# A change to a kernel

A Trainium2 kernel in Tile. Each change is traced through the code before it is run; then its result is given, and at the end why.

## The inputs

From the reference program:

~~~python
D_MODEL = 1024
BATCH = 1
SEQ = 256
DEPTH = 1
MIX_DIM = D_MODEL
HEAD_DIM = 64
ATTN_DIM = MIX_DIM // 2
N_ATTN_HEADS = ATTN_DIM // HEAD_DIM
POOL_DIM = MIX_DIM - ATTN_DIM
POOL_WINDOWS = (2, 4, 8, 16)
N_POOL_GROUPS = len(POOL_WINDOWS)
POOL_GROUP_DIM = POOL_DIM // N_POOL_GROUPS
Q_BLOCK = 128
IN_DIM = POOL_DIM + 3 * ATTN_DIM + N_ATTN_HEADS
N_EXPERT_GROUPS = 4
EXPERTS_PER_GROUP = 8
TOP_K = 2
D_EXPERT = D_MODEL // 2
PLE_DIM = 256
EPS = 1e-6
kernel_name = "hybrid_pool_fox_hmoe_ple"
_drawn_inputs = setup_inputs
def setup_inputs(seed: int = 0) -> dict:
    key = jax.random.key(seed)
    ks = jax.random.split(key, 24)
    L, D, H = DEPTH, D_MODEL, N_ATTN_HEADS
    G, E, F = N_EXPERT_GROUPS, EXPERTS_PER_GROUP, D_EXPERT
    nrm = lambda k, shape, fan_in: jax.random.normal(k, shape, jnp.float32) * (fan_in ** -0.5)
    gain = lambda k, shape: 1.0 + 0.02 * jax.random.normal(k, shape, jnp.float32)
    return {
        "x": jax.random.normal(ks[0], (BATCH, SEQ, D), jnp.float32),
        "p": jax.random.normal(ks[1], (L, BATCH, SEQ, PLE_DIM), jnp.float32),
        "g_mix": gain(ks[2], (L, D)),
        "w_in": nrm(ks[3], (L, D, IN_DIM), D),
        "b_f": jnp.linspace(1.0, 4.0, H, dtype=jnp.float32)[None, :] + 0.1 * jax.random.normal(ks[4], (L, H), jnp.float32),
        "w_pool": nrm(ks[5], (L, N_POOL_GROUPS, POOL_GROUP_DIM, POOL_GROUP_DIM), POOL_GROUP_DIM),
        "s_pool": gain(ks[6], (L, POOL_DIM)),
        "w_out": nrm(ks[7], (L, MIX_DIM, D), MIX_DIM),
        "g_ffn": gain(ks[8], (L, D)),
        "w_grp": nrm(ks[9], (L, D, G), D),
        "b_grp": 0.01 * jax.random.normal(ks[10], (L, G), jnp.float32),
        "w_rt": nrm(ks[11], (L, D, G * E), D),
        "b_rt": 0.01 * jax.random.normal(ks[12], (L, G * E), jnp.float32),
        "w_e_gate": nrm(ks[13], (L, G, E, D, F), D),
        "w_e_up": nrm(ks[14], (L, G, E, D, F), D),
        "w_e_down": nrm(ks[15], (L, G, E, F, D), F),
        "g_ple": gain(ks[16], (L, D)),
        "w_ple_gate": nrm(ks[17], (L, D, D), D),
        "w_ple_proj": nrm(ks[18], (L, PLE_DIM, D), PLE_DIM),
        "g_final": gain(ks[19], (D,)),
    }
def setup_inputs(seed=0):
    import zlib
    import numpy as np
    out = dict(_drawn_inputs(seed))
    spreads = {}
    factors = {'s_pool': 2.706,
     'b_grp': 8.0,
     'b_rt': 17.559,
     'g_ple': 64.0,
     'g_final': 8.009,
     'g_ffn': 3.869}
    for name, (base, spread) in spreads.items():
        noise = np.random.default_rng([zlib.crc32(name.encode()), seed]).standard_normal(out[name].shape)
        drawn = base * np.exp(spread * noise) if base else spread * noise
        out[name] = __import__('jax').numpy.asarray(drawn.astype(out[name].dtype))
    for name, factor in factors.items():
        out[name] = (out[name] * factor).astype(out[name].dtype)
    return out
~~~

## The kernel

This version passes the check below. Parts that the changes do not touch are left out, as marked.

~~~python
from contextlib import ExitStack
import concourse.bass as bass
import concourse.tile as tile
from concourse import mybir
from concourse.masks import make_identity
from concourse._compat import with_exitstack
F32 = mybir.dt.float32
F32R = mybir.dt.float32r
BF = mybir.dt.bfloat16
I32 = mybir.dt.int32
U32 = mybir.dt.uint32
AF = mybir.ActivationFunctionType
# ... lines 13 to 20 left out
def layer_kernel(ctx, tc, x, p, g_mix, w_in, b_f, w_pool, s_pool, w_out, g_ffn, w_grp, b_grp,
# ... lines 22 to 27 left out
    const = ctx.enter_context(tc.tile_pool(name="const", bufs=1))
    big = ctx.enter_context(tc.tile_pool(name="big", bufs=1))
    wk = ctx.enter_context(tc.tile_pool(name="wk", bufs=1))
    st = ctx.enter_context(tc.tile_pool(name="st", bufs=1))
    psA = ctx.enter_context(tc.tile_pool(name="psA", bufs=2, space=PSUM))
    psB = ctx.enter_context(tc.tile_pool(name="psB", bufs=4, space=PSUM))
    def acc(name):
        return psA.tile([128, 512], F32, tag="acc", name=name)
    def tb_(name):
# ... lines 37 to 40 left out
        return big.tile([128, 2048], dt, tag=f"R{i}", name=name)
    def halves(ids, name, rows):
        ts = [big.tile([128, 1024], F32, tag=f"R{i}", name=f"{name}{z}")
              .rearrange("p (k c) -> p k c", k=rows // 2) for z, i in enumerate(ids)]
        return ts, lambda r: ts[r // (rows // 2)][:, r % (rows // 2), :]
    def quarter(i, name, dt=F32):
        return big.tile([128, 1024], dt, tag=f"Q{i}", name=name)
# ... lines 48 to 57 left out
    w_v = [t for kh in range(2) for t in halves((f"{8 + kh}a", f"{8 + kh}b"), f"w_v{kh}", 4)[0]]
    def load_v(k2):
        nc.sync.dma_start(w_v[k2], win_v[:, 2 * k2:2 * k2 + 2, 1536:2048])
# ... lines 61 to 64 left out
    for k2 in range(4):
        load_v(k2)
    wf = quarter(3, "wf")[:, 0:64].rearrange("p (k c) -> p k c", k=8)
    nc.sync.dma_start(wf, win_v[:, :, 2048:2056])
    sprow = quarter(1, "sprow")[0:4, 0:128]
    nc.sync.dma_start(sprow, s_pool[0].rearrange("(g p) -> g p", p=128))
    w_u = by_cols(10, "w_u", 0)
    rows = const.tile([1, 44], F32, name="rows")
    nc.sync.dma_start(rows[:, 0:8], b_f)
    nc.sync.dma_start(rows[:, 8:12], b_grp)
    nc.sync.dma_start(rows[:, 12:44], b_rt)
# ... lines 76 to 80 left out
    gf = const.tile([128, 8], F32, name="gf")
    nc.sync.dma_start(gf, g_ffn[0].rearrange("(p k) -> p k", k=8))
# ... lines 83 to 128 left out
    def sumsq(dst, src, name):
        junk = wk.tile([128, src.shape[1]], BF, tag="b", bufs=2, name=name)
        return nc.scalar.activation(junk, src, AF.Square, scale=D ** -0.5, accum_out=dst)
# ... lines 132 to 143 left out
    for k2 in range(4):
        pieces.append((f"v{k2}", w_v[k2]))
# ... lines 146 to 183 left out
    slot1 = const.tile([128, 32], F32, name="slot1")
    nc.gpsimd.iota(slot1, pattern=[[1, 32]], base=1, channel_multiplier=0,
# ... lines 186 to 209 left out
    def x_transposes(tb, kh):
        pt = (tb_ if kh else acc)(f"at{tb}{kh}")
        for k4 in range(4):
            nc.tensor.transpose(pt[:, k4 * 128:(k4 + 1) * 128], X[:, tb, 4 * kh + k4::8], ident)
        return pt.rearrange("p (k t) -> p k t", k=4), wk.tile([128, 4, 128], F32, tag="a", bufs=3, name=f"a32{tb}{kh}")
    def x_gain(ats, tb, kh):
        pt, a32 = ats[tb, kh]
        nc.vector.tensor_tensor(a32, pt, gm[:, 4 * kh:4 * kh + 4, None].to_broadcast([128, 4, 128]), op=ALU.mult)
    def x_split(ats, tb, kh, eng=nc.vector):
        r = (slice(None), slice(4 * kh, 4 * kh + 4), slice(tb * 128, (tb + 1) * 128))
        nc.scalar.copy(aTh[r], ats[tb, kh][1])
        eng.tensor_tensor(aTl[r], ats[tb, kh][1], aTh[r].bitcast(F32), op=ALU.subtract)
# ... lines 222 to 225 left out
    def v_step(k2, tb):
        wh, wl = ready[f"v{k2}"]
        ts = slice(tb * 128, (tb + 1) * 128)
        for kk in range(2):
            k = 2 * k2 + kk
            mm3(ps_v[tb], (aTh[:, k, ts], aTl[:, k, ts]), (wh[:, kk, :], wl[:, kk, :]), k == 0, k == 7)
    spin = tb_("spin")
    for i in range(8):
        nc.tensor.matmul(spin[:, 0:128], lhsT=ones, rhs=ones, start=True, stop=True)
    ats = {(tb, kh): x_transposes(tb, kh) for kh in range(2) for tb in range(2)}
# ... lines 236 to 256 left out
    wfs = quarter(2, "wfs", F32R)[:, 0:128].rearrange("p (k z c) -> p k z c", z=2, k=8)
# ... lines 258 to 267 left out
    for tb in range(2):
        nc.scalar.activation(V[:, tb, :], ps_v[tb], AF.Copy, scale=r1[:, tb:tb + 1])
    psf = tb_("ps_f")
# ... lines 271 to 274 left out
    psb = tb_("ps_b")
    nc.tensor.matmul(psb[:, :44], lhsT=ones[0:1, :], rhs=rows, start=True, stop=True)
    split_upto(6)
    dg = wk.tile([128, 2, 128], F32, tag="k", bufs=3, name="dg")
    for tb in range(2):
        nc.vector.tensor_scalar(dg[:, tb, :], ident, r1[:, tb:tb + 1], None, op0=ALU.mult)
    fT = wk.tile([16, T], F32, tag="k", bufs=3, name="fT")
# ... lines 282 to 295 left out
    cTh = [quarter(z, f"cTh{z}", F32R).rearrange("p (m t) -> p m t", m=4) for z in range(2)]
    cTl = [quarter(2, "cTl0", F32R).rearrange("p (m t) -> p m t", m=4)]
# ... lines 298 to 308 left out
    def pool_map(g):
        ps = bankB(f"ps_y{g}")
        nc.tensor.matmul(ps[:, :T], lhsT=wpl[:, g, :], rhs=U[:, g, :], start=True, stop=True)
        nc.scalar.activation(cTh[0][:, g, :], ps[:, :T], AF.Copy, scale=sp[:, g:g + 1])
# ... lines 313 to 315 left out
    pss = tb_("ps_s")
    nc.tensor.transpose(pss[:, 0:4], sprow, ident[0:4, 0:4])
    psr = tb_("ps_r")
    for tb in range(2):
        nc.tensor.matmul(psr[:, tb * 128:(tb + 1) * 128], lhsT=ones, rhs=dg[:, tb, :], start=True, stop=True)
    rB = wk.tile([128, T], F32, tag="k", bufs=3, name="rB")
# ... lines 322 to 327 left out
    LF = wk.tile([128, 2, 4, 32], F32, tag="k", bufs=3, name="LF")
    nc.gpsimd.memset(LF, 0.0)
    warm = st.tile([1, 1], F32, name="warm")
    psz = tb_("ps_z")
# ... lines 332 to 352 left out
    fe_b = fe[:, :, None, :].to_broadcast([128, 2, 4, 8])
    fm_b = fm[:, :, None, :].to_broadcast([128, 2, 4, 8])
# ... lines 355 to 359 left out
    psc = tb_("ps_c")
# ... lines 361 to 364 left out
    chi = wk.tile([128, T], F32R, tag="k", bufs=3, name="chi")
# ... lines 366 to 369 left out
    def bias_rows(name, tag, hi, lo, one):
        c = wk.tile([128, T], F32R, tag=tag, name=name)
# ... lines 372 to 382 left out
    def scores(hp):
        S = [acc(f"S{2 * hp + s}") for s in range(2)]
# ... lines 385 to 403 left out
        for s in range(2):
            Pm = wk.tile([128, 384], F32, tag="a", bufs=3, name=f"P{2 * hp + s}")
# ... lines 406 to 419 left out
    def p_transposes(hp, Ps):
        pts = []
        for s in range(2):
            pt = tb_(f"pt{2 * hp + s}")
            for b in range(3):
                nc.tensor.transpose(pt[:, b * 128:(b + 1) * 128], Ps[s][:, b * 128:(b + 1) * 128], ident)
            PT = wk.tile([128, 384], F32, tag="b", bufs=2, name=f"PT{2 * hp + s}")
# ... lines 427 to 429 left out
    def values(hp, pts):
        if hp == 0:
            cTl.append(big.tile([128, 1024], F32R, tag="R5b", name="cTl1").rearrange("p (m t) -> p m t", m=4))
        po = tb_(f"pv{hp}")
# ... lines 434 to 473 left out
    for h in range(2):
        nc.gpsimd.tensor_tensor(wr[:, h], wr[:, h], gfn[:, h, :, None].to_broadcast([128, 4, 36]), op=ALU.mult)
# ... lines 476 to 490 left out
    oq0 = wk.tile([128, 2, 128], F32, tag="c0", name="oq0")
    orr0 = wk.tile([128, 2, 128], F32, tag="c1", name="or0")
# ... lines 493 to 501 left out
    def half_transposes(tb, dh):
        pt = tb_(f"tt{tb}{dh}")
        for k in range(4):
            nc.tensor.transpose(pt[:, k * 128:(k + 1) * 128], chunk(tb, dh, k), ident)
        if dh == 0:
            tTs[tb] = quarter(0, f"tT{tb}").rearrange("p (h k t) -> p h k t", h=2, k=4)
        nc.scalar.copy(tTs[tb][:, dh], pt.rearrange("p (k t) -> p k t", k=4))
    def half_logits(tb, dh, ks=range(4)):
        if tb not in psls:
            psls[tb] = acc(f"ps_l{tb}")
# ... lines 512 to 516 left out
    def choose_group(tb):
# ... lines 518 to 521 left out
        nc.vector.scalar_tensor_tensor(goh[:, tb, :], L[:, tb, 0:4], gmx[:, t1], grev,
                                       op0=ALU.is_equal, op1=ALU.mult)
        nc.vector.tensor_reduce(gfi[:, t1], goh[:, tb, :], axis=AX.X, op=ALU.max)
        nc.vector.scalar_tensor_tensor(ML[:, tb, :].rearrange("p (g e) -> p g e", g=4),
                                       goh[:, tb, :, None].to_broadcast([128, 4, 8]), gfi[:, t1],
                                       L[:, tb, 4:36].rearrange("p (g e) -> p g e", g=4),
                                       op0=ALU.subtract, op1=ALU.add)
    def choose_experts(tb):
        nc.vector.max(tv[:, tb, :], ML[:, tb, :])
        nc.vector.max_index(ti[:, tb, :], tv[:, tb, :], ML[:, tb, :])
        nc.vector.tensor_tensor(oh[:, tb], ti[:, tb, 0:2, None].to_broadcast([128, 2, 32]),
                                iou[:, None, :].to_broadcast([128, 2, 32]), op=ALU.is_equal)
    def count(tb):
        pcs = pcss[tb] = acc(f"ps_cs{tb}")
# ... lines 536 to 540 left out
    def first_slots(tb):
# ... lines 542 to 546 left out
        nc.vector.tensor_tensor(e4(oq0[:, tb, :]), pcss[tb][:, 0:4, None].to_broadcast([128, 4, 32]),
                                slot1[:, None, :].to_broadcast([128, 4, 32]), op=ALU.is_equal)
        yield
        nc.vector.tensor_tensor(e4(orr0[:, tb, :]), e4(oq0[:, tb, :]),
                                selr[:, :, None].to_broadcast([128, 4, 32]), op=ALU.mult)
# ... lines 552 to 554 left out
    def first_gather(tb, ks):
        for k in ks:
            if k not in g0:
                g0[k] = tb_(f"g0{k}") if k in (4, 5) else bankB(f"g0{k}")
            nc.tensor.matmul(g0[k][:, 0:128], lhsT=X[:, tb, k::8], rhs=orr0[:, tb, :],
                             start=tb == 0, stop=tb == 1)
    def first_gain(ks):
        for k in ks:
            if k % 2:
                nc.scalar.activation(xgs[0][:, k, :], g0[k][:, 0:128], AF.Copy, scale=gf[:, k:k + 1])
            else:
                nc.vector.tensor_scalar(xgs[0][:, k, :], g0[k][:, 0:128], gf[:, k:k + 1], None, op0=ALU.mult)
# ... lines 567 to 608 left out
    xgs, sws = {}, {}
    xgs[0] = quarter(0, "xg0").rearrange("p (k s) -> p k s", k=8)
# ... lines 611 to 626 left out
    def combine_weights():
# ... lines 628 to 635 left out
        nc.vector.tensor_tensor(comb, oh[:, :, 0, :], w1[:, :, None].to_broadcast([128, 2, 32]), op=ALU.mult)
        comb2 = st.tile([128, 2, 32], F32, tag="ML", name="comb2")
        nc.vector.tensor_tensor(comb2, oh[:, :, 1, :], w2[:, :, None].to_broadcast([128, 2, 32]), op=ALU.mult)
# ... lines 639 to 641 left out
    def token_places():
        for tb in range(2):
            nc.vector.tensor_scalar(gsel[:, tb, :], goh[:, tb, :], gfi[:, tb:tb + 1], None, op0=ALU.is_equal)
        pct = tb_("ps_ct")
# ... lines 646 to 663 left out
        nc.vector.tensor_scalar(aux[:, :, :, 0], tok[:, :, None].to_broadcast([128, 2, 4]), fit, None, op0=ALU.mult)
        nc.vector.tensor_scalar(aux[:, :, :, 1], ones[:, 0:8].rearrange("p (b g) -> p b g", b=2), fit, None,
                                op0=ALU.mult)
        nc.vector.tensor_copy(aux[:, :, :, 2], r2[:, :, None].to_broadcast([128, 2, 4]))
# ... lines 668 to 674 left out
    def stream(name, src):
        i = queue.pop(0)
        rows = src.shape[1]
        if isinstance(i, tuple):
            ts, row = halves(i, name, rows)
            for z, t in enumerate(ts):
                nc.sync.dma_start(t, src[:, z * rows // 2:(z + 1) * rows // 2, :])
            return i, row
        w = region(i, name).rearrange("p (k c) -> p k c", k=rows)
# ... lines 684 to 690 left out
    def load_first(z):
        t = quarter(3 - z, f"w_first{z}").rearrange("p (k f) -> p k f", k=2)
        nc.sync.dma_start(t, wg_v[0, :, 2 * z:2 * z + 2, :])
        first[z] = t
    def load_last():
        gu, dn, used = {}, {}, []
        for j in range(2):
            e = NE - 2 + j
            for kh in range(2):
                for nm, v in (("g", wg_v), ("u", wu_v)):
                    i, gu[nm, j, kh] = stream(f"w{nm}{e}{kh}", v[e, :, 4 * kh:4 * kh + 4, :])
# ... lines 702 to 707 left out
                    dn[j, h] = lambda c, w=w: w[:, c // 2, c % 2, :]
                else:
                    dn[j, h] = stream(f"wd{e}{h}", wd_v[e, :, h])[1]
        queue.extend(used)
        return gu, dn
    def load_pair(pi):
        if pi == NE // 2 - 1:
            return load_last()
        es = (2 * pi, 2 * pi + 1)
        gu, dn, used = {}, {}, []
        for kh in range(2):
            for nm, v in (("g", wg_v), ("u", wu_v)):
                for j, e in enumerate(es):
                    if (nm, e, kh) == ("g", 0, 0):
                        load_first(0)
                        gu[nm, j, kh] = lambda r: first[r // 2][:, r % 2, :]
                        continue
                    i, gu[nm, j, kh] = stream(f"w{nm}{e}{kh}", v[e, :, 4 * kh:4 * kh + 4, :])
                    used.append(i)
                    if (nm, e, kh) == ("u", 3, 0):
                        load_first(1)
        for ch in range(2):
            for j, e in enumerate(es):
                if (e, ch) == (3, 0):
                    extra = quarter(1, "wd_extra")
                    nc.sync.dma_start(extra, wd_v[e, :, 0, 0, :])
                    i = queue.pop(0)
                    rest = big.tile([128, 1024], F32, tag=f"R{i[0]}", name="wd_rest")
                    nc.sync.dma_start(rest, wd_v[e, :, 0, 1, :])
                    dn[j, ch] = lambda r: rest if r else extra
                else:
                    i, dn[j, ch] = stream(f"wd{e}{ch}", wd_v[e, :, ch])
                used.append(i)
        if pi == 0:
            used[0:2] = [("8a", "9a"), ("8b", "9b")]
        queue.extend(used)
        return gu, dn
    Xc, auxc, rowi, smalls, ocs = {}, {}, {}, {}, {}
    def small(g):
        if g not in smalls:
            smalls[g] = st.tile([128, 9], F32, name=f"small{g}")
        return smalls[g]
    def in_group(g):
        pg_ = wk.tile([128, 2, 128], F32, tag="c0", name=f"ing{g}")
        for tb in range(2):
            nc.vector.tensor_scalar(pg_[:, tb, :], place1, place[:, tb, g:g + 1], None, op0=ALU.is_equal)
        return pg_
    def compact(g):
        pg_ = in_group(g)
        pa = tb_(f"aux{g}p")
        for tb in range(2):
            nc.tensor.matmul(pa[:, 0:19], lhsT=pg_[:, tb, :], rhs=aux[:, tb, g, :], start=tb == 0, stop=tb == 1)
        auxc[g] = st.tile([128, 19], F32, tag="auxc", bufs=2, name=f"auxc{g}")
        nc.vector.tensor_copy(auxc[g], pa[:, 0:19])
        Xc[g] = xrows[g % 2]
        for dh in range(2):
            px = tb_(f"xc{g}{dh}")
            ds = slice(dh * 512, (dh + 1) * 512)
            for tb in range(2):
                nc.tensor.matmul(px, lhsT=pg_[:, tb, :], rhs=X[:, tb, ds], start=tb == 0, stop=tb == 1)
            nc.scalar.copy(Xc[g][:, ds], px)
    def row_numbers(g):
        rowi[g] = st.tile([128, 1], I32, name=f"rowi{g}")
# ... lines 771 to 798 stand in the diff
        sws[q] = wk.tile([128, 128], F32, tag="k", bufs=3, name=f"sw{q}")
        nc.scalar.copy(sws[q], pw[:, 0:128])
    pair_w = load_pair(0)
    def gate_up(pi, kh, gu, pg):
        xg = xgs[pi // 2]
        for k in range(4 * kh, 4 * kh + 4):
            for c in range(4):
                j = c % 2
                sl = 64 * (pi % 2) + 32 * j
                nc.tensor.matmul(pg[32 * c:32 * c + 32, :], lhsT=xg[:, k, sl:sl + 32],
                                 rhs=gu["gu"[c // 2], j, kh](k % 4), start=k == 0, stop=k == 7,
                                 tile_position=(0, 32 * c))
    def hidden(pi, pg):
        act = wk.tile([128, 512], F32, tag="a", bufs=3, name=f"act{pi}")
        nc.scalar.activation(act[64:128, :], pg[0:64, :], AF.Silu)
        nc.vector.tensor_mul(act[64:128, :], act[64:128, :], pg[64:128, :])
        return act
    def hidden_transposes(pi, act):
        pa = tb_(f"pa{pi}")
        for c in range(4):
            f0 = 256 * (c // 2)
            nc.tensor.transpose(pa[:, c * 64:(c + 1) * 64], act[64:128, f0 + c % 2:f0 + 256:2],
                                ident[64:128, 64:128])
        at = wk.tile([128, 4, 64], F32, tag="b", bufs=2, name=f"at{pi}")
        nc.vector.tensor_copy(at, pa[:, :256].rearrange("p (c s) -> p c s", c=4))
        return at
    def down(pi, act, dn, between=None):
        at = hidden_transposes(pi, act)
        if between:
            between()
        pd = acc(f"pd{pi}")
        for c in range(4):
            for gI in range(4):
                j, dh = gI % 2, gI // 2
                nc.tensor.matmul(pd[32 * gI:32 * gI + 32, :], lhsT=at[:, c, 32 * j:32 * j + 32],
                                 rhs=dn[j, c // 2](c % 2)[:, dh * 512:(dh + 1) * 512],
                                 start=c == 0, stop=c == 3, tile_position=(0, 32 * gI))
        return pd
    def stack(pi, pd, ys):
        rs = slice(64 * (pi % 2), 64 * (pi % 2) + 64)
        nc.scalar.copy(ys[rs, 0:512], pd[0:64, :])
        nc.vector.tensor_copy(ys[rs, 512:1024], pd[64:128, :])
    Ys = {}
    def scatter(q, ys):
        g, last = q // 2, q == NQ - 2
        if q % 2 == 0:
            Ys[g] = [bankB(f"Y{g}{dh}") for dh in range(2)]
        for dh in range(2):
            nc.tensor.matmul(Ys[g][dh], lhsT=sws[q], rhs=ys[:, dh * 512:(dh + 1) * 512],
                             start=q % 2 == 0, stop=q % 2 == 1 or last)
    def load_embedding():
        p_in = wk.tile([128, 2, 256], F32, tag="b", bufs=2, name="p_in")
        nc.sync.dma_start(p_in, p[0, 0].rearrange("(b p) e -> p b e", p=128))
        i, wpp = stream("wpp", w_ple_proj[0].rearrange("(p k) c -> p k c", k=2))
        queue.append(i)
        return p_in, wpp
    def embedding(p_in, wpp):
        psp = tb_("ps_p")
        for k in range(2):
            for tb in range(2):
                nc.tensor.transpose(psp[:, k * 256 + tb * 128:k * 256 + (tb + 1) * 128],
                                    p_in[:, tb, k::2], ident)
        pT = wk.tile([128, 2, T], F32, tag="a", bufs=3, name="pT")
        nc.vector.tensor_copy(pT, psp.rearrange("p (k t) -> p k t", k=2))
        for i in range(4):
            ps = tb_(f"pp{i}")
            for k in range(2):
                nc.tensor.matmul(ps, lhsT=pT[:, k, (i // 2) * 128:(i // 2 + 1) * 128],
                                 rhs=wpp(k)[:, (i % 2) * 512:(i % 2 + 1) * 512], start=k == 0, stop=k == 1)
            nc.scalar.copy(PP[i // 2][:, (i % 2) * 512:(i % 2 + 1) * 512], ps)
    def load_gate():
        v = w_ple_gate[0].rearrange("(q p k) c -> q p k c", q=4, k=2)
        return [stream(f"wpg{i}", v[i])[1] for i in range(4)]
    pws = [pair_w, load_pair(1)]
    p0, p1 = queue[0:8], queue[8:20]
    queue[0:20] = p1[0:4] + p0[0:4] + p1[4:8] + p0[4:8] + p1[8:12]
    pgs0 = [acc(f"pg{pi}") for pi in range(2)]
    gate_up(0, 0, pws[0][0], pgs0[0])
    gate_up(1, 0, pws[1][0], pgs0[1])
    first_gather(1, (4, 5))
    for k in (6, 7):
        for tb in range(2):
            first_gather(tb, (k,))
    first_gain(range(4, 8))
    gate_up(0, 1, pws[0][0], pgs0[0])
    act0 = hidden(0, pgs0[0])
    combine_weights()
    token_places()
    gate_up(1, 1, pws[1][0], pgs0[1])
    pair_w = load_pair(2)
    yss = {0: quarter(3, "ys0")}
    pd = down(0, act0, pws[0][1])
    act1 = hidden(1, pgs0[1])
    stack(0, pd, yss[0])
# ... lines 893 to 907 stand in the diff
    LG = 3
    def chunk2(m):
        q, k = m // 2, m % 2
        return slice(256 * q + k, 256 * (q + 1), 2)
    def last_gain():
        nc.gpsimd.dma_start(gfB[0:1, :], g_final.rearrange("(o d) -> o d", o=1))
        pgs_ = [tb_(f"gfb{dh}") for dh in range(2)]
        for dh in range(2):
            nc.tensor.matmul(pgs_[dh], lhsT=ones[0:1, :], rhs=gfB[0:1, dh * 512:(dh + 1) * 512], start=True, stop=True)
        for dh in range(2):
            nc.scalar.activation(gfB[:, dh * 512:(dh + 1) * 512], pgs_[dh], AF.Copy, scale=RAW)
    def add_rows(g):
        for dh in range(2):
            xs = Xc[g][:, dh * 512:(dh + 1) * 512]
            nc.vector.tensor_add(xs, xs, Ys[g][dh])
    def half_norm(g):
        half_squares(g)
        half_root(g)
    def half_squares(g, dhs=range(2)):
        for dh in dhs:
            sumsq(small(g)[:, 1 + dh:2 + dh], Xc[g][:, dh * 512:(dh + 1) * 512], f"sq3{g}{dh}")
    def half_root(g):
        s = small(g)[:, 1:3]
        r3[g] = small(g)[:, 3:4]
        rsqrt(r3[g], s[:, 0:1], s[:, 1:2], f"r3s{g}", True)
    def fin_tile(g):
        if g < LG:
            return two_halves(r_ht, f"fin{g}")
        t = big.tile([128, 2048], F32, tag="X", name=f"fin{g}")
        return [t[:, 0:1024], t[:, 1024:2048]]
    fins = {}
    def turn(g, mh):
        hT = fins[g][0].rearrange("p (m t) -> p m t", m=8)
        pt = tb_(f"ht{g}{mh}")
        for m4 in range(4):
            nc.tensor.transpose(pt[:, m4 * 128:(m4 + 1) * 128], Xc[g][:, chunk2(4 * mh + m4)], ident)
        nc.vector.tensor_tensor(hT[:, 4 * mh:4 * mh + 4, :], pt.rearrange("p (m t) -> p m t", m=4),
                                gpm[:, 4 * mh:4 * mh + 4, None].to_broadcast([128, 4, 128]), op=ALU.mult)
        hTs[g] = hT
    def z_direct(g, ms):
        if g not in Z:
            Z[g] = [bankB(f"Z{g}{i}") for i in range(2)]
        for m in ms:
            for i in range(2):
                nc.tensor.matmul(Z[g][i], lhsT=hTs[g][:, m, :], rhs=wpg[m // 2](m % 2)[:, 512 * i:512 * i + 512],
                                 start=m == 0, stop=m == 7)
    def z_keep():
        for i in range(2):
            nc.scalar.copy(fins[LG][0][:, 512 * i:512 * i + 512], Z[LG][i])
    def z_again():
        Z[LG] = [bankB(f"Ze{i}") for i in range(4)]
        for i in range(4):
            nc.tensor.matmul(Z[LG][i][:, 0:256], lhsT=ident, rhs=fins[LG][0][:, 256 * i:256 * i + 256], start=True,
                             stop=False)
    def embedding_rows(g, dh):
        if dh == 0:
            ings[g] = in_group(g)
            PPc[g] = fins[g][1]
        ds = slice(dh * 512, (dh + 1) * 512)
        pp = tb_(f"ppc{g}{dh}")
        for tb in range(2):
            nc.tensor.matmul(pp, lhsT=ings[g][:, tb, :], rhs=PP[tb][:, ds], start=tb == 0, stop=tb == 1)
        nc.scalar.activation(PPc[g][:, ds], pp, AF.Copy, scale=0.5)
    def gates(g):
        c = 1024 // len(Z[g])
        for i, z in enumerate(Z[g]):
            nc.scalar.activation(fins[g][0][:, c * i:c * i + c], z[:, 0:c], AF.Tanh, scale=r3[g])
    def finish(g, o):
        sg, n = fins[g][0], len(Z[g])
        us = [slice(1024 // n * i, 1024 // n * (i + 1)) for i in range(n)]
        hs = [slice(dh * 512, (dh + 1) * 512) for dh in range(2)]
        s4, r4 = small(g)[:, 4:8], small(g)[:, 8:9]
        for i, u in enumerate(us):
# ... lines 981 to 990 stand in the diff
        nc.gpsimd.indirect_dma_start(out[0], bass.IndirectOffsetOnAxis(ap=rowi[g].bitcast(U32), axis=0), o, None,
                                     bounds_check=T - 1, oob_is_err=False)
    def dense_path():
        tD = [t.rearrange("p (k t) -> p k t", k=4) for t in two_halves(r_ht, "tD")]
        for tb in range(2):
            for kh in range(2):
                pt = tb_(f"td{tb}{kh}")
                for k4 in range(4):
                    nc.tensor.transpose(pt[:, k4 * 128:(k4 + 1) * 128], X[:, tb, 4 * kh + k4::8], ident)
                nc.vector.tensor_copy(tD[kh][:, :, tb * 128:(tb + 1) * 128],
                                      pt.rearrange("p (k t) -> p k t", k=4))
        dgd = wk.tile([128, 2, 128], F32, tag="c0", name="dgd")
        prd = tb_("prd")
        for tb in range(2):
            nc.vector.tensor_scalar(dgd[:, tb, :], ident, r2[:, tb:tb + 1], None, op0=ALU.mult)
            nc.tensor.matmul(prd[:, tb * 128:(tb + 1) * 128], lhsT=ones, rhs=dgd[:, tb, :], start=True, stop=True)
        rbd = wk.tile([128, T], F32, tag="c1", name="rbd")
        nc.vector.tensor_copy(rbd, prd[:, :T])
        for k in range(8):
            t = tD[k // 4][:, k % 4, :]
            nc.vector.scalar_tensor_tensor(t, t, gf[:, k:k + 1], rbd,
                                           op0=ALU.mult, op1=ALU.mult)
        wdd_v = w_e_down[0].rearrange("g e (c p) d -> (g e) p c d", p=128)
        wgu_v = [v[0].rearrange("g e (p k) f -> (g e) p k f", k=8) for v in (w_e_gate, w_e_up)]
        with tc.For_i(0, NE, 1) as e:
            aD = [wk.tile([128, 2, T], F32, tag="b", bufs=2, name=f"aD{z}") for z in range(2)]
            for c in range(4):
                ph = [acc(f"ph{c}{j}") for j in range(2)]
                for j in range(2):
                    wgu = quarter(1 + j, f"wgu{c}{j}").rearrange("p (k f) -> p k f", k=8)
                    nc.gpsimd.dma_start(wgu, wgu_v[j][bass.ds(e, 1), :, :, c * 128:(c + 1) * 128]
                                      .rearrange("o p k f -> p (o k) f"))
                    for k in range(8):
                        nc.tensor.matmul(ph[j][:, :T], lhsT=wgu[:, k, :], rhs=tD[k // 4][:, k % 4, :],
                                         start=k == 0, stop=k == 7)
                a = aD[c // 2][:, c % 2, :]
                nc.scalar.activation(a, ph[0][:, :T], AF.Silu)
                nc.vector.tensor_mul(a, a, ph[1][:, :T])
            cc = st.tile([128, 2], F32, tag="cc", name="cc")
            nc.vector.tensor_copy(cc, comb[:, :, bass.ds(e, 1)].rearrange("p b o -> p (b o)"))
            for dh in range(2):
                pdd = [tb_(f"pdd{dh}{tb}") for tb in range(2)]
                for c in range(4):
                    wdc = wk.tile([128, 512], F32, tag="a", bufs=3, name=f"wdc{dh}{c}")
                    nc.gpsimd.dma_start(wdc, wdd_v[bass.ds(e, 1), :, c, dh * 512:(dh + 1) * 512]
                                      .rearrange("o p d -> p (o d)"))
                    for tb in range(2):
                        nc.tensor.matmul(pdd[tb], lhsT=aD[c // 2][:, c % 2, tb * 128:(tb + 1) * 128], rhs=wdc,
                                         start=c == 0, stop=c == 3)
                for tb in range(2):
                    xs = X[:, tb, dh * 512:(dh + 1) * 512]
                    nc.vector.scalar_tensor_tensor(xs, pdd[tb], cc[:, tb:tb + 1], xs, op0=ALU.mult, op1=ALU.add)
        hD = [t.rearrange("p (m t) -> p m t", m=4) for t in two_halves(r_ht, "hD")]
        for tb in range(2):
            for mh in range(2):
                pt = tb_(f"hd{tb}{mh}")
                for m4 in range(4):
                    nc.tensor.transpose(pt[:, m4 * 128:(m4 + 1) * 128], X[:, tb, chunk2(4 * mh + m4)], ident)
                nc.vector.tensor_tensor(hD[mh][:, :, tb * 128:(tb + 1) * 128],
                                        pt.rearrange("p (m t) -> p m t", m=4),
                                        gpm[:, 4 * mh:4 * mh + 4, None].to_broadcast([128, 4, 128]), op=ALU.mult)
        sD = st.tile([128, 2, 4], F32, name="sD")
        for tb in range(2):
            for dh in range(2):
                sumsq(sD[:, tb, dh:dh + 1], X[:, tb, dh * 512:(dh + 1) * 512], f"sqd{tb}{dh}")
            rD = st.tile([128, 2], F32, name=f"rD{tb}")
            rsqrt(rD[:, 0:1], sD[:, tb, 0:1], sD[:, tb, 1:2], f"rd3{tb}", True)
            for dh in range(2):
                ds = slice(dh * 512, (dh + 1) * 512)
                xs = X[:, tb, ds]
                zD = acc(f"zd{tb}{dh}")
                for m in range(8):
                    nc.tensor.matmul(zD, lhsT=hD[m // 4][:, m % 4, tb * 128:(tb + 1) * 128], rhs=wpg[m // 2](m % 2)[:, ds],
                                     start=m == 0, stop=m == 7)
                sg = wk.tile([128, 512], F32, tag="a", bufs=3, name=f"sgd{tb}{dh}")
                nc.scalar.activation(sg, zD, AF.Tanh, scale=rD[:, 0:1])
                nc.vector.scalar_tensor_tensor(sg, sg, 1.0, PP[tb][:, ds], op0=ALU.add, op1=ALU.mult)
                nc.vector.scalar_tensor_tensor(xs, sg, 0.5, xs, op0=ALU.mult, op1=ALU.add)
                sumsq(sD[:, tb, 2 + dh:3 + dh], xs, f"sqe{tb}{dh}")
            rsqrt(rD[:, 1:2], sD[:, tb, 2:3], sD[:, tb, 3:4], f"rd4{tb}", True)
            for dh in range(2):
                ds = slice(dh * 512, (dh + 1) * 512)
# ... lines 1073 to 1081 stand in the diff
        return slice(64 * (pi % 2), 64 * (pi % 2) + 64)
    def gained(pi):
        yTs[pi] = wk.tile([128, 8, 64], F32, tag="a", bufs=3, name=f"yT{pi}")
        pt = tb_(f"yt{pi}")
        rs = half_of(pi)
        for m in range(8):
            nc.tensor.transpose(pt[:, m * 64:(m + 1) * 64], yss[pi // 2][rs, chunk2(m)], ident[rs, rs])
        nc.vector.tensor_tensor(yTs[pi], pt.rearrange("p (m s) -> p m s", m=8),
                                gpm[:, :, None].to_broadcast([128, 8, 64]), op=ALU.mult)
    def z_rows(pi, ms=range(8)):
        if ms[0] == 0:
            zls[pi] = acc(f"zl{pi}")
        for m in ms:
            for dh in range(2):
                nc.tensor.matmul(zls[pi][64 * dh:64 * dh + 64, :], lhsT=yTs[pi][:, m, :],
                                 rhs=wpg[m // 2](m % 2)[:, dh * 512:(dh + 1) * 512],
                                 start=m == 0, stop=m == 7, tile_position=(0, 64 * dh))
        if ms[-1] == 7:
            if pi == NP - 4:
                zs[pi // 2] = quarter(0, "zs6")
            stack(pi, zls[pi], zs[pi // 2])
    def z_scatter(q, gs, n=128):
        for g in gs:
            nc.tensor.matmul(Z[LG][g][:, 0:256], lhsT=sws[q][0:n, :], rhs=zs[q][0:n, 256 * g:256 * g + 256],
                             start=False, stop=False)
    zs = {}
    sw1 = last_o = oq1 = None
    def last_slots():
        nonlocal oq1
        oq1 = wk.tile([128, 128], F32, tag="c0", name="oq1")
        nc.vector.tensor_tensor(oq1.rearrange("p (g s) -> p g s", g=4),
                                auxc[LG][:, 18:19, None].to_broadcast([128, 4, 32]),
                                slot1[:, None, :].to_broadcast([128, 4, 32]), op=ALU.is_equal)
        nc.vector.tensor_scalar(oq1, oq1, auxc[LG][:, 10:11], None, op0=ALU.mult)
    def last_weights():
        nonlocal sw1
        ps = tb_("sw1p")
        nc.tensor.transpose(ps[:, 0:128], oq1, ident)
        sw1 = wk.tile([128, 128], F32, tag="c1", name="sw1")
        nc.scalar.copy(sw1, ps[:, 0:128])
    def last_rows_home():
        nonlocal last_o
        zs[NQ - 1], last_o = two_halves(r_ht, "last")
    def new_fin(g):
        fins[g] = fin_tile(g)
    def scatter_q(q):
        scatter(q, yss[q])
    todo = {pi: [[], [], [], []] for pi in range(2, NP - 1)}
    def plan(pi, *places):
        for have, new in zip(todo[pi], places):
# ... lines 1132 to 1154 stand in the diff
                 [lambda e=e: half_norm(e)])
            end = [lambda e=e: gates(e), lambda e=e: finish(e, fins[e][1])]
        if g == 1:
            plan(at + 1, zs_of(e, 0, 1, 2), zs_of(e, 3), zs_of(e, 4), zs_of(e, 5, 6, 7))
            plan(at + 2, [], emb_of(e)[:1], emb_of(e)[1:], end)
        elif g == 2:
            plan(at, [], [], [], zs_of(e, 0, 1, 2))
            plan(at + 1, zs_of(e, 3, 4), zs_of(e, 5), zs_of(e, 6), zs_of(e, 7) + emb_of(e) + end)
        elif g == 3:
            plan(at, [], [], [], zs_of(e, 0, 1, 2, 3))
            plan(at + 1, zs_of(e, 4, 5), zs_of(e, 6), zs_of(e, 7), end[:1])
            plan(at + 2, end[1:])
    plan(2, [], [], [], [lambda: embedding(*emb)])
    plan(4, [], [], [], [last_gain])
    plan(10, [lambda: compact(LG), lambda: new_fin(LG), lambda: row_numbers(LG)],
         [lambda: turn(LG, 0), lambda: turn(LG, 1)], zs_of(LG, 0), zs_of(LG, 1, 2, 3) + [lambda: new_fin(LG - 1)] +
         emb_of(LG - 1))
    plan(11, zs_of(LG, 4, 5), [], [], zs_of(LG, 6, 7) + [z_keep] + emb_of(LG))
    plan(12, [], [], [], [lambda: gained(12)])
    plan(13, zr(12, 0, 1), zr(12, 2), [], zr(12, 3, 4, 5, 6, 7) + [last_slots, lambda: scatter_q(NQ - 2), last_weights,
                                                                    lambda: gained(13), lambda: add_rows(LG)])
    plan(14, [z_again] + zr(13, 0, 1, 2), zr(13, 3, 4), zr(13, 5),
         zr(13, 6, 7) + [lambda: gained(14), last_rows_home, lambda: z_scatter(NQ - 2, range(4))])
    rv = nc.values_load(ovi[0:1, 0:1], min_val=0, max_val=1)
    def fill(pi, n):
        for f in todo[pi][n]:
            f()
    for pi in range(2, NP - 1):
        gu, dn = pair_w
        if pi == 2:
            PP = two_halves(split_region(), "PP")
            emb = load_embedding()
        if pi == 4:
            wpg = load_gate()
            r_ht = split_region()
            gfB = quarter(3, "gfB")
        if pi == 8:
            todo[pi][0].pop(0)()
            in_order.close()
            with tc.If(rv > 0):
                dense_path()
            in_order.enter_context(tc.manual_schedule(engines=ordered))
        pair_w = load_pair(pi + 1)
        pg = acc(f"pg{pi}")
        gate_up(pi, 0, gu, pg)
        fill(pi, 0)
        if pi % 2 == 0:
            yss[pi // 2] = quarter(1, f"ys{pi // 2}")
        gate_up(pi, 1, gu, pg)
        act = hidden(pi, pg)
        fill(pi, 1)
        pd = down(pi, act, dn, lambda: fill(pi, 2))
        stack(pi, pd, yss[pi // 2])
        fill(pi, 3)
    pi, Q = NP - 1, NQ - 1
    gu, dn = pair_w
    ys, Zl = yss[Q], Z[LG]
    pgs, acts, ats1, zl1 = {}, {}, {}, {}
    wide = last_o[:, 0:512].rearrange("p (j d c) -> p j d c", j=2, d=2)
    zw = quarter(0, "zw")[:, 0:256]
    def rows_of(j):
        return slice(half_of(pi).start + 32 * j, half_of(pi).start + 32 * j + 32)
    def gate_up1(j, kh):
        if kh == 0:
            pgs[j] = acc(f"pg{pi}{j}")
        for k in range(4 * kh, 4 * kh + 4):
            for c in range(4):
                nc.tensor.matmul(pgs[j][32 * c:32 * c + 32, 0:256], lhsT=xgs[Q][:, k, rows_of(j)],
                                 rhs=gu["gu"[c // 2], j, kh](k % 4)[:, 256 * (c % 2):256 * (c % 2) + 256],
                                 start=k == 0, stop=k == 7, tile_position=(0, 32 * c))
    def hidden1(j):
        a = acts[j] = wk.tile([128, 256], F32, tag="a", bufs=3, name=f"act{pi}{j}")
        nc.scalar.activation(a[64:128, :], pgs[j][0:64, 0:256], AF.Silu)
        nc.vector.tensor_mul(a[64:128, :], a[64:128, :], pgs[j][64:128, 0:256])
    def hidden_transposes1(j):
        pa = tb_(f"pa{pi}{j}")
# ... lines 1231 to 1233 left out
        ats1[j] = wk.tile([128, 2, 64], F32, tag="b", bufs=2, name=f"at{pi}{j}")
        nc.vector.tensor_copy(ats1[j], pa[:, 0:128].rearrange("p (c s) -> p c s", c=2))
    def down1(j, dh, rhs):
        pd = (tb_ if dh else acc)(f"pd{pi}{j}{dh}")
# ... lines 1238 to 1250 left out
    def y_last(dh):
        ds = slice(dh * 512, (dh + 1) * 512)
        pys = tb_(f"yl{dh}")
        nc.tensor.matmul(pys, lhsT=sws[Q], rhs=ys[:, ds], start=True, stop=True)
        nc.vector.tensor_add(Xc[LG][:, ds], Xc[LG][:, ds], pys)
    def gained1(j, dh):
        if pi not in yTs:
            yTs[pi] = wk.tile([128, 8, 64], F32, tag="a", bufs=3, name=f"yT{pi}")
        pt = tb_(f"yt{pi}{j}{dh}")
        nc.tensor.transpose(pt[:, 0:128], wide[:, j, dh, :], ident)
        nc.vector.tensor_tensor(yTs[pi][:, 4 * dh:4 * dh + 4, 32 * j:32 * j + 32],
                                pt[:, 0:128].rearrange("p (m s) -> p m s", m=4),
                                gpm[:, 4 * dh:4 * dh + 4, None].to_broadcast([128, 4, 32]), op=ALU.mult)
    def z_rows1(j, ms):
        if ms[0] == 0:
            zl1[j] = acc(f"zl{pi}{j}")
# ... lines 1267 to 1304 left out
    half_squares(LG, (0,))
    z_rows1(1, (2, 3))
    y_last(1)
    half_squares(LG, (1,))
    z_rows1(1, range(4, 8))
    half_root(LG)
# ... lines 1311 to 1315 left out
    gates(LG)
    finish(LG, last_o)
# ... lines 1318 to 1340 left out
~~~

## The check

Each version is built for the chip and then run in the instruction-level simulator with its race detector on. The run must end, and the outputs must be finite and agree with the reference within bounds. A version can fail by a data race, a semaphore race, a deadlock, NaN or inf, wrong values, a read of memory that it has not written, or a refusal by the build. The simulator fills memory that was never written with NaN and refuses most reads of bytes that still belong to an earlier tile. Tile gives a tile its slot at its first write; tiles of one tag take their slots in the order in which the code first writes them, while other ready work may be reordered; a deadlock over slots is found when the kernel is built.

## Change 1, to the kernel above

~~~diff
--- before.py
+++ after.py
@@ -771,28 +771,37 @@
         free = small(g)[:, 0:1]
         nc.vector.tensor_scalar(free, auxc[g][:, 1:2], -1.0, 1.0, op0=ALU.mult, op1=ALU.add)
         nc.vector.scalar_tensor_tensor(rowi[g], free, past, auxc[g][:, 0:1], op0=ALU.mult, op1=ALU.add)
-    def one_hots(q):
-        a, e = auxc[q // 2], 11 + 4 * (q % 2)
-        oo = wk.tile([128, 2, 128], F32, tag="c1", name=f"oq{q}")
-        nc.vector.tensor_tensor(oo[:, 0, :].rearrange("p (e s) -> p e s", e=4),
-                                a[:, e:e + 4, None].to_broadcast([128, 4, 32]),
-                                slot1[:, None, :].to_broadcast([128, 4, 32]), op=ALU.is_equal)
-        nc.vector.tensor_scalar(oo[:, 1, :], oo[:, 0, :], a[:, 2:3], None, op0=ALU.mult)
-        return oo[:, 0, :], oo[:, 1, :]
-    def gather(q, kh, orr, bank=tb_):
-        if q not in xgs:
-            xgs[q] = quarter((0, 2)[q % 2], f"xg{q}").rearrange("p (k s) -> p k s", k=8)
-        pg = bank(f"pgx{q}{kh}")
-        for k4 in range(4):
-            nc.tensor.matmul(pg[:, k4 * 128:(k4 + 1) * 128], lhsT=Xc[q // 2][:, 4 * kh + k4::8], rhs=orr,
-                             start=True, stop=True)
-        nc.vector.tensor_tensor(xgs[q][:, 4 * kh:4 * kh + 4, :], pg.rearrange("p (k t) -> p k t", k=4),
-                                gf[:, 4 * kh:4 * kh + 4, None].to_broadcast([128, 4, 128]), op=ALU.mult)
-    def spread_weights(q, oq):
-        oc = ocs[q] = wk.tile([128, 128], F32, tag="c2", name=f"oc{q}")
-        e = 3 + 4 * (q % 2)
-        nc.vector.tensor_tensor(oc.rearrange("p (e s) -> p e s", e=4), oq.rearrange("p (e s) -> p e s", e=4),
-                                auxc[q // 2][:, e:e + 4, None].to_broadcast([128, 4, 32]), op=ALU.mult)
+    def one_hots(g):
+        a = auxc[g]
+        oo = wk.tile([128, 2, 128], F32, tag="c1", name=f"oq{g}")
+        oc = wk.tile([128, 2, 128], F32, tag="c2", name=f"oc{g}")
+        for z in range(2):
+            q = 2 * g + z
+            at4 = lambda c: a[:, c + 4 * z:c + 4 * z + 4, None].to_broadcast([128, 4, 32])
+            o4 = oo[:, z, :].rearrange("p (e s) -> p e s", e=4)
+            nc.vector.tensor_tensor(o4, at4(11), slot1[:, None, :].to_broadcast([128, 4, 32]), op=ALU.is_equal)
+            ocs[q] = oc[:, z, :]
+            nc.vector.tensor_tensor(ocs[q].rearrange("p (e s) -> p e s", e=4), o4, at4(3), op=ALU.mult)
+        nc.vector.tensor_scalar(oo, oo, a[:, 2:3], None, op0=ALU.mult)
+        return oo
+    def gather(g, k2, oo, bank=tb_):
+        for z in range(2):
+            if 2 * g + z not in xgs:
+                xgs[2 * g + z] = quarter((0, 2)[z], f"xg{2 * g + z}").rearrange("p (k s) -> p k s", k=8)
+        pg = bank(f"pgx{g}{k2}")
+        for k in range(2):
+            nc.tensor.matmul(pg[:, k * 256:(k + 1) * 256], lhsT=Xc[g][:, 2 * k2 + k::8],
+                             rhs=oo.rearrange("p z s -> p (z s)"), start=True, stop=True)
+        pk = pg.rearrange("p (k t) -> p k t", k=2)
+        for z in range(2):
+            if (g, z) == (0, 0):
+                continue
+            o, i = xgs[2 * g + z][:, 2 * k2:2 * k2 + 2, :], pk[:, :, 128 * z:128 * z + 128]
+            if z:
+                nc.vector.tensor_tensor(o, i, gf[:, 2 * k2:2 * k2 + 2, None].to_broadcast([128, 2, 128]), op=ALU.mult)
+            else:
+                for k in range(2):
+                    nc.scalar.activation(o[:, k, :], i[:, k, :], AF.Copy, scale=gf[:, 2 * k2 + k:2 * k2 + k + 1])
     def scatter_weights(q):
         pw = tb_(f"sw{q}p")
         nc.tensor.transpose(pw[:, 0:128], ocs[q], ident)
@@ -893,15 +902,12 @@
     pd = down(1, act1, pws[1][1])
     xrows = two_halves(split_region(), "xrows")
     compact(0)
-    oq, orr = one_hots(0)
-    spread_weights(0, oq)
+    oo = one_hots(0)
     scatter_weights(0)
-    oq, orr = one_hots(1)
-    spread_weights(1, oq)
+    scatter_weights(1)
     stack(1, pd, yss[0])
-    for kh in range(2):
-        gather(1, kh, orr)
-    scatter_weights(1)
+    for k2 in range(4):
+        gather(0, k2, oo)
     gpm = gp.rearrange("p q k -> p (q k)")
     nc.gpsimd.tensor_scalar(gpm, gpm, 0.5 * RAW, None, op0=ALU.mult)
     hTs, PPc, Z, r3, ings = {}, {}, {}, {}, {}
@@ -981,10 +987,10 @@
             nc.vector.scalar_tensor_tensor(sg[:, u], sg[:, u], 1.0, PPc[g][:, u], op0=ALU.add, op1=ALU.mult)
             nc.vector.tensor_add(Xc[g][:, u], Xc[g][:, u], sg[:, u])
             sumsq(s4[:, i:i + 1], Xc[g][:, u], f"sq4{g}{i}")
+            if n == 4 and i == 3:
+                for j in (1, 2):
+                    nc.vector.tensor_add(s4[:, 0:1], s4[:, 0:1], s4[:, j:j + 1])
         nc.vector.tensor_tensor(o[:, hs[0]], Xc[g][:, hs[0]], gfB[:, hs[0]], op=ALU.mult)
-        if n == 4:
-            nc.vector.tensor_add(s4[:, 0:1], s4[:, 0:1], s4[:, 1:2])
-            nc.vector.tensor_add(s4[:, 0:1], s4[:, 0:1], s4[:, 2:3])
         rsqrt(r4, s4[:, 0:1], s4[:, n - 1:n], f"r4s{g}", True)
         nc.scalar.activation(o[:, hs[0]], o[:, hs[0]], AF.Copy, scale=r4)
         nc.vector.scalar_tensor_tensor(o[:, hs[1]], Xc[g][:, hs[1]], r4, gfB[:, hs[1]], op0=ALU.mult, op1=ALU.mult)
@@ -1073,9 +1079,8 @@
                 nc.vector.scalar_tensor_tensor(X[:, tb, ds], X[:, tb, ds], rD[:, 1:2], gfB[:, ds], op0=ALU.mult,
                                                op1=ALU.mult)
         nc.gpsimd.dma_start(out[0].rearrange("(b p) d -> p b d", p=128), X)
-    def new_quad(q):
-        oqs[q] = one_hots(q)
-        spread_weights(q, oqs[q][0])
+    def new_slots(g):
+        oqs[g] = one_hots(g)
     oqs = {}
     yTs, zls, ysl, zsl = {}, {}, {}, {}
     def half_of(pi):
@@ -1132,23 +1137,21 @@
             have.extend(new)
     def zs_of(g, *ms):
         return [lambda m=m: z_direct(g, (m,)) for m in ms]
-    def quad_rows(q):
-        return ([lambda: scatter_weights(q), lambda: gather(q, 0, oqs[q][1])],
-                [lambda: gather(q, 1, oqs[q][1], acc)])
+    def group_rows(g):
+        return ([lambda: scatter_weights(2 * g), lambda: gather(g, 0, oqs[g])],
+                [lambda: gather(g, 1, oqs[g], acc), lambda: gather(g, 2, oqs[g]),
+                 lambda: scatter_weights(2 * g + 1), lambda: gather(g, 3, oqs[g])])
     def zr(pi, *ms):
         return [lambda: z_rows(pi, ms)]
     def emb_of(g):
         return [lambda dh=dh: embedding_rows(g, dh) for dh in range(2)]
     for g in range(LG + 1):
-        rows = quad_rows(2 * g + 1)
         if g:
-            plan(4 * g, [lambda g=g: scatter_q(2 * g - 1), lambda g=g: new_quad(2 * g + 1), lambda g=g: add_rows(g - 1)],
-                 *rows)
+            plan(4 * g, [lambda g=g: scatter_q(2 * g - 1), lambda g=g: add_rows(g - 1)])
         if g < LG:
             plan(4 * g + 2, [lambda g=g: scatter_q(2 * g), lambda g=g: row_numbers(g)])
-            plan(4 * g + 3, [lambda: compact(1), lambda: new_quad(2)] if g == 0 else
-                 [lambda g=g: compact(g + 1), lambda g=g: new_quad(2 * g + 2)] if g == 1 else [lambda: new_quad(6)],
-                 *quad_rows(2 * g + 2))
+            plan(4 * g + 3, [lambda g=g: compact(g + 1), lambda g=g: new_slots(g + 1)] if g < LG - 1 else
+                 [lambda: new_slots(LG)], *group_rows(g + 1))
         e, at = g - 1, 4 * g
         if g:
             plan(at, [], [], [lambda e=e: e < LG - 1 and new_fin(e), lambda e=e: turn(e, 0), lambda e=e: turn(e, 1)],
~~~

### Trace

1. Hunks in order.
- Hunk 1: `one_hots(g)` now builds both quads of a group in `oo` (tag `c1`, [128,2,128]) and `oc` (tag `c2`, grown to [128,2,128]); `spread_weights` is removed. `gather(g, k2, oo)` does two 256-column matmuls per PSUM tile and evacuates quad `2g` on ScalarE into tag `Q0` and quad `2g+1` on VectorE into tag `Q2`.
- Hunk 2: prologue order: `one_hots(0)`, `scatter_weights(0)`, `scatter_weights(1)` (tag `k`, `bufs=3`), `stack`, four gathers.
- Hunk 3: in `finish`, the two `s4` adds move ahead of the `o[:, hs[0]]` product.
- Hunk 4: `new_quad` becomes `new_slots(g)`.
- Hunk 5: all gathers and both `scatter_weights` of group `g+1` are planned at pair `4g+3`; pair `4g` keeps `scatter_q` and `add_rows`.

2. Values in `one_hots`. For z=0, `at4(11)` reads columns 11:15 and `at4(3)` columns 3:7; for z=1, 15:19 and 7:11. These equal the old `e = 11 + 4 * (q % 2)` and `e = 3 + 4 * (q % 2)`, and fit the 19 columns of `auxc`. `oc` is formed from `o4` before `tensor_scalar(oo, oo, a[:, 2:3], ...)` scales `oo` in place; Tile tracks that write-after-read. Both halves are written before the scaling reads them.

3. Indices in `gather`. `lhsT=Xc[g][:, 2 * k2 + k::8]` gives chunks 0,1 for k2=0, 2,3 for k2=1, 6,7 for k2=3, each 128 columns. The output columns 0:256 and 256:512 fill one 512-column bank, each with `start=True, stop=True`. The Trainium skill page "PSUM — Partial Sum Buffer" states that a first matmul clears bits and not data, so chunk k=0 survives. `pk[:, k, 128z:128z+128]` is quad z of chunk `2*k2+k`, scaled by `gf[:, 2*k2+k]`. The mapping matches the old one.

4. Does the two-engine read of `pg` collide? ScalarE (z=0) and VectorE (z=1) read the same bank and quadrants of one tile. Tile serialises same-bank pairs of two engines within a tensor, so they get an order. For g=0 `continue` skips z=0, leaving `xg0` as `first_gain` wrote it.

5. Slots: `quarter(i, ...)` is `big.tile(..., tag=f"Q{i}")` in a pool with `bufs=1`, so `Q0` and `Q2` have one slot each. A new tile can be first written only after every access to the previous tile of the tag has finished.

6. Who reads `xgs[q]`? `gate_up` takes `xg = xgs[pi // 2]`, so quad q is read by pairs 2q and 2q+1. The loop body order is `gate_up(pi, 0)`, `fill(pi, 0)`, `gate_up(pi, 1)`, `hidden`, `fill(pi, 1)`, `down` with `fill(pi, 2)`, `stack`, `fill(pi, 3)`. `*group_rows(g + 1)` lands in places 1 and 2.
- Pair 3 (g=0): `xg2` takes `Q0` from `xg0`, last read in pair 1. `xg3` takes `Q2` from `xg1`, last read by `gate_up(3, 1)`, which precedes `fill(3, 1)`.
- Pair 7: `xg4` follows `xg2` (pairs 4, 5); `xg5` follows `xg3` (pairs 6, 7, done before `fill(7, 1)`).
- Pair 11: `xg6` and `xg7` likewise. `zs6` takes `Q0` in `z_rows(12)` at `fill(13, 3)`, after `gate_up(13, 1)`, unchanged.
No cycle arises on `Q0` or `Q2`.

7. Does `dense_path` clash on `Q2`? It contains `wgu = quarter(1 + j, f"wgu{c}{j}")`, which is `Q1` for j=0 and `Q2` for j=1. It is traced at `if pi == 8:` inside `with tc.If(rv > 0):`, before `gate_up(8, 0)`.
- Before the change: `xg3` (Q2) was last read in pair 7, and `xg5` was first written by `gather(5, 0, ...)` at `fill(8, 1)`, after the `If`. `Q2` held no live tile across the block.
- After the change: `gather(2, 0, oqs[2])` at `fill(7, 1)` writes `xg5` into `Q2`. Its readers are `gate_up(10, ·)` and `gate_up(11, ·)`, traced after the `If`.
So `xg5` holds the only `Q2` slot from pair 7 to pair 11. The first write of `wgu01`, `nc.gpsimd.dma_start(wgu, ...)`, comes later in code than the first write of `xg5` and needs its release. That release waits for the matmuls of pair 11.

8. Can pair 11 be moved ahead of the `If`? The block is scheduled as one unit, so either it precedes pair 11 or follows it. The engines are under `tc.manual_schedule(engines=ordered)`, closed before the block and re-entered after it; the definition of `ordered` is left out. Slots settle the matter regardless. The block writes `ph = [acc(...) for j in range(2)]` under tag `acc`, before `pg8` to `pg11` in code order, and tiles of one tag are first written in code order. `pg11` therefore comes after `ph` tiles, `ph01` is first written by a matmul with `lhsT=wgu[:, k, :]` of `wgu01`, and `wgu01` waits for the last read of `xg5`, a matmul into `pg11`. That is a closed cycle, present in the traced program whatever value `rv` takes.

9. Other tags across the `If`. `rbd` takes `c1`: `oq2` is last read by `gather(2, 3)` at `fill(7, 2)`, so it is free. `dgd` takes `c0`: `ing2` ends within `compact(2)`. `c2` is last read by `scatter_weights(5)` at `fill(7, 2)`. `todo[8][0].pop(0)()` is still `scatter_q(3)`, which releases `ys3` on `Q1` for `wgu00`. These close; `Q2` alone stays occupied.

10. Tag `k`, three slots. `sw0` and `sw1` are written in the prologue; `scatter_q(0)` at `fill(2, 0)` frees `sw0`. Pair 3 writes `sw2` and `sw3` while `sw1` lives until `fill(4, 0)`: three live, which fits. Pair 7: `sw2` is freed at `fill(6, 0)`, leaving `sw3`, `sw4`, `sw5`. Pair 11: `sw5`, `sw6`, `sw7`. The count never exceeds three among the printed tiles; the tag of `comb` is in lines left out.

11. PSUM `acc`, two slots, at `fill(pi, 2)`: `pg` has been consumed by `hidden`, `gather(g, 1, oqs[g], acc)` takes a slot, and `pd` follows, as before the change. The `tb_` tiles of the remaining gathers are each read directly after their matmuls and free their slots without later work.

12. Hunk 3. With n=4 and i=3 the adds read `s4[:, 0:3]`, written by `sumsq` at i=0,1,2. `rsqrt` then reads `s4[:, 0:1]` and `s4[:, 3:4]`, the same sum as before. With n=2 the branch is skipped. Space: the SBUF total cannot be formed from the printed lines.

13. Weighing. Indices, values and the bank sharing in `gather` close. The one fault found is the slot cycle of steps 7 and 8: `xg5` occupies `Q2` across the conditional block that needs `Q2` for `wgu01`, while the readers of `xg5` are ordered behind that block. It does not depend on the schedule or the data, and a deadlock over slots is found at build, ahead of any run-time fault. A refusal for SBUF space is possible but not shown. The forecast is a deadlock reported when the kernel is built.

Verdict before the run: it deadlocks (chance of passing: 6 in 100).

### Result

The version deadlocked.

~~~text
DeadlockException: Deadlock detected!
Tile wgu01_2497 (needed by I-2428, BassTileConditionalBlock from kernel.py::1197) is waiting for a slot of tag 'Q2' of pool 'big' (bufs=1); all of that tag's slots are held by xg5_2370.
Tile wg190_2761 (needed by I-2762, InstDMACopy from kernel.py::684) is waiting for a slot of tag 'R7' of pool 'big' (bufs=1); all of that tag's slots are held by wg160_2282.
Tile wu180_2763 (needed by I-2764, InstDMACopy from kernel.py::684) is waiting for a slot of tag 'R10' of pool 'big' (bufs=1); all of that tag's slots are held by wg170_2284.
Tile wu190_2765 (needed by I-2766, InstDMACopy from kernel.py::684) is waiting for a slot of tag 'R16' of pool 'big' (bufs=1); all of that tag's slots are held by wu160_2286.
Tile wg181_2767 (needed by I-2768, InstDMACopy from kernel.py::684) is waiting for a slot of tag 'R12' of pool 'big' (bufs=1); all of that tag's slots are held by wu170_2288.
Tile wg191_2769 (needed by I-2770, InstDMACopy from kernel.py::684) is waiting for a slot of tag 'R13' of pool 'big' (bufs=1); all of that tag's slots are held by wg161_2290.
Tile wu181_2771 (needed by I-2772, InstDMACopy from kernel.py::684) is waiting for a slot of tag 'R14' of pool 'big' (bufs=1); all of that tag's slots are held by wg171_2292.
Tile wu191_2773 (needed by I-2774, InstDMACopy from kernel.py::684) is waiting for a slot of tag 'R19' of pool 'big' (bufs=1); all of that tag's slots are held by wu161_2294.
Tile wd180_2775 (needed by I-2776, InstDMACopy from kernel.py::684) is waiting for a slot of tag 'R2' of pool 'big' (bufs=1); all of that tag's slots are held by wu171_2296.
Tile wd190_2777 (needed by I-2778, InstDMACopy from kernel.py::684) is waiting for a slot of tag 'R3' of pool 'big' (bufs=1); all of that tag's slots are held by wd160_2298.
Tile wd181_2779 (needed by I-2780, InstDMACopy from kernel.py::684) is waiting for a slot of tag 'R4' of pool 'big' (bufs=1); all of that tag's slots are held by wd170_2300.
[cut]
~~~

## Trying a fix

Steps 7 and 8 found it: `wgu01_2497`, needed by conditional block I-2428, waits for `Q2`, bufs=1, held by `xg5_2370`. The other printed lines are weight loads waiting behind it; the message is cut. The block must leave `Q2` alone; `Q1` already serves `wgu00`.

~~~diff
--- before.py
+++ after.py
@@ -1024,5 +1024,5 @@
                 ph = [acc(f"ph{c}{j}") for j in range(2)]
                 for j in range(2):
-                    wgu = quarter(1 + j, f"wgu{c}{j}").rearrange("p (k f) -> p k f", k=8)
+                    wgu = quarter(1, f"wgu{c}{j}").rearrange("p (k f) -> p k f", k=8)
                     nc.gpsimd.dma_start(wgu, wgu_v[j][bass.ds(e, 1), :, :, c * 128:(c + 1) * 128]
                                       .rearrange("o p k f -> p (o k) f"))
~~~

Each `wgu` is read only by the eight matmuls after its load, so eight tiles can take turns on `Q1`. `ys3` leaves `Q1` through `scatter_q(3)` before the block, and `ys4` is written after it. `xg5` then keeps `Q2` unopposed until pair 11. No tag grows by this patch. What remains is the SBUF total, the tag of `comb`, or a second slot cycle hidden by the first; these weigh less than the closed cycle. Chance of passing: 85 in 100.

The patched version passed the check.

The run confirms that the slot cycle is gone and that none of the risks in the forecast stops this version; the patched version was not run on a chip. The source of `rv` is in left-out lines, so it is not shown whether the run took the branch; the pass shows that the block builds with `wgu` on `Q1`, not that its values were computed there. The patch cures the fault. It gives up the overlap in `dense_path` between loading one `wgu` and the matmuls on the other. "The block must leave `Q2` alone" is too strong: writing `xg5` after the block would also do.

## Why change 1 failed

The rule comes from the code and the message: a one-slot tag passes to a new tile only after the holder's last access, and the conditional block needs all its slots as one unit. Before the change the same `quarter(1 + j, ...)` line was safe, because quad 5 was first gathered at `fill(8, 1)`, after the block, and quad 3 was last read in pair 7.

On a chip. The build stops while the instructions are being ordered, so no program exists and nothing reaches a chip.

The trace in hindsight. The forecast was right. Step 7 decided it, with step 8 closing the cycle. Step 6 ends with "No cycle arises on `Q0` or `Q2`", which holds only among the tiles listed there. Step 8 left the definition of `ordered` aside; the message names the waiting tile and the holder, not the path through `pg11`, so that path remains likely. Step 10 left the tag of `comb` to unprinted lines, and step 12 could not sum SBUF. The patched version's pass, with those lines unchanged, settles both for the build, and supports the index, value and shared-bank checks of steps 2 to 4 in the simulator only.

To carry over. When a change makes a tile live longer, by an earlier first write or a later last access, list the tags allocated inside any `tc.If` block that now lies between the two. If the block needs a slot of the same tag, and every slot of it is held by tiles whose last accesses cannot be placed ahead of the block, the build deadlocks, whether or not the branch would be taken. With `bufs=1`, as here, one such tile is enough.
